# Two-layer hybrid block: differential attention, mLSTM and spatially gated MLP

A Trainium2 kernel in Tile, and a series of changes to it. Each change is traced through the code, then its result is given.

Each `project` call takes the next entry of `UNITS`, splits its weight columns into high and low float32r pieces, and accumulates three matmuls per piece into each of four PSUM tiles of tag `pj`, which a `consumer` then evacuates. Every `un.mm` call ends in `tick`, which runs functions queued by `later` when they fall due and then, once `clock["next"]` is reached, lets `pump` advance the first generator in `bg`, so attention, mLSTM and transposes are interleaved with projections. Large tiles live in the single-slot tags of pool `big`, smaller ones in `wk`; a slot passes to the next tile of its tag after the last access to the tile that holds it. `tc.manual_schedule` lists all five engines, so each takes its instructions in the order in which the code issues them. The Trainium skill, page "DMA: Bandwidth & Descriptors", adds that a DMA's wait is made on the issuing sequencer, so a `gpsimd` load that waits holds up Pool.

## The inputs

The reference program's inputs, by name, type and shape:

~~~text
x: float32 [1, 512, 1024]
l0_pre_g: float32 [1024]
l0_w_in: float32 [1024, 8200]
l0_b_igate: float32 [4]
l0_b_fgate: float32 [4]
l0_conv_w: float32 [4, 1024]
l0_conv_b: float32 [1024]
l0_lambda_q1: float32 [64]
l0_lambda_k1: float32 [64]
l0_lambda_q2: float32 [64]
l0_lambda_k2: float32 [64]
l0_da_head_g: float32 [128]
l0_ml_head_g: float32 [256]
l0_w_out: float32 [2048, 1024]
l0_post_g: float32 [1024]
l1_pre_g: float32 [1024]
l1_w_in: float32 [1024, 6144]
l1_sg_norm_g: float32 [2048]
l1_w_spatial: float32 [8, 128, 128]
l1_b_spatial: float32 [8, 128]
l1_w_out: float32 [2048, 1024]
l1_post_g: float32 [1024]
~~~

## The kernel

This version passes the check below.

~~~python
from concourse import bass as _bass
from concourse import mybir as _my
from concourse.masks import make_identity
F32 = _my.dt.float32
F32R = _my.dt.float32r
BF16 = _my.dt.bfloat16
AF = _my.ActivationFunctionType
ALU = _my.AluOpType
AX = _my.AxisListType
P = 128
T = 512
NT = T // P
D = 1024
ND = D // P
EPS = 1e-6
LAM_INIT = 0.8 - 0.6 * 1.0
NEG = -3.0e38
WARM = 13
WARM2 = 4
WB = 9
ATT = (4, 4, 5, 5)
MLS = 3
G1 = 2
YW, YS = 8, 3
R1, R2, R3 = 4, 5, 4
AHEAD = 7
DA_Q, DA_K, DA_V, DA_Z = 0, 1024, 2048, 3072
ML_QK, ML_V, ML_I, ML_O, ML_Z = 4096, 5120, 6144, 6152, 7176
C_DAG, C_MLG, C_CW, C_CB, C_SG, C_N = 0, 1, 3, 35, 43, 59
def hybrid_kernel(tc, x, pre_g0, w_in0, b_ig, b_fg, conv_w, conv_b, lq1, lk1, lq2, lk2,
                  da_g, ml_g, w_out0, post_g0, pre_g1, w_in1, sg_g, w_sp, b_sp, w_out1,
                  post_g1, out):
    nc = tc.nc
    x = x[0]
    out = out[0]
    PSUM = _bass.MemoryType.PSUM
    from contextlib import ExitStack
    with ExitStack() as ctx:
        big = ctx.enter_context(tc.tile_pool(name="big", bufs=1))
        wk = ctx.enter_context(tc.tile_pool(name="wk", bufs=1))
        ps = ctx.enter_context(tc.tile_pool(name="ps", bufs=1, space=PSUM))
        dr = ctx.enter_context(tc.tile_pool(name="dr", bufs=1, space=_bass.MemoryType.DRAM))
        def slot(tag, name, dtype=F32, shape=(P, 4, 512)):
            return big.tile(list(shape), dtype, name=name, tag=tag)
        def pst(tag, name):
            return ps.tile([P, 512], F32, name=name, tag=tag, bufs=2 if tag == "s" else 1)
        def st(n, name):
            return wk.tile([P, n], F32, name=name, tag=f"st{n}", bufs=6)
        ident = wk.tile([P, P], F32, name="ident")
        make_identity(nc, ident)
        tri = wk.tile([P, P], F32, name="tri")
        nc.gpsimd.memset(tri, 0.0)
        nc.gpsimd.affine_select(out=tri, in_=tri, pattern=[[-1, P]], compare_op=ALU.is_ge,
                                fill=NEG, base=0, channel_multiplier=1)
        ones = wk.tile([P, P], F32, name="ones")
        nc.vector.memset(ones, 1.0)
        mhalf = wk.tile([P, 8], F32, name="mhalf")
        nc.vector.memset(mhalf, -0.5)
        def rstd_of(dst, ssum, n, k):
            nc.vector.tensor_scalar(dst, ssum, 1.0 / n, EPS, ALU.mult, ALU.add)
            nc.gpsimd.tensor_tensor(dst, dst, mhalf[:, :k], ALU.pow)
        xt = {}
        def load_x(i, engs):
            xt[i] = wk.tile([P, 2, 512], F32, name=f"x{i}", tag="p", bufs=2)
            for hf in range(2):
                engs[hf].dma_start(xt[i][:, hf, :],
                                   x[i * P:(i + 1) * P, hf * 512:(hf + 1) * 512])
        rows = wk.tile([P, P], F32, name="rows", tag="sz", bufs=2)
        v8 = lambda a, k: a.rearrange("(k p) -> k p", k=k)
        nc.scalar.preload_act_table(AF.Square)
        xt[0] = wk.tile([P, 2, 512], F32, name="x0", tag="p", bufs=2)
        nc.sync.dma_start(xt[0], x[0:P, :].rearrange("p (h d) -> p h d", h=2))
        gb0 = wk.tile([P, D], F32, name="gb0", tag="pg")
        nc.sync.dma_start(gb0, pre_g0.partition_broadcast(P))
        g0 = [gb0[:, :512], gb0[:, 512:]]
        warm = wk.tile([P, 512], BF16, name="warm", tag="aT", bufs=2)
        nc.vector.memset(warm, 0.0)
        wps = pst("t", "wps")
        def warm_up(n):
            for _ in range(n):
                nc.tensor.matmul(wps, lhsT=warm[:, :P], rhs=warm, start=True, stop=True)
        warm_up(WARM)
        cols = wk.tile([P, C_N], F32, name="cols")
        dag = wk.tile([P, 1], F32, name="dag")
        def load_rows():
            for r, k, a in ((C_DAG, 1, v8(da_g, 1)),
                            (C_MLG, 2, v8(ml_g, 2)),
                            (C_CW, 32, conv_w.rearrange("j (k p) -> (j k) p", k=8)),
                            (C_CB, 8, v8(conv_b, 8)), (C_SG, 16, v8(sg_g, 16))):
                nc.sync.dma_start(rows[r:r + k, :], a)
        def other_cols():
            cps = pst("t", "cps1")
            nc.tensor.transpose(cps[:, :C_N], rows[:C_N, :], ident[:C_N, :C_N])
            nc.vector.tensor_copy(cols, cps[:, :C_N])
            nc.vector.tensor_scalar(dag, cols[:, C_DAG:C_DAG + 1], 1.0 - LAM_INIT, None, ALU.mult)
        def col(i):
            return cols[:, i:i + 1]
        up = lambda n: list(range(n))
        kmap = [g * 4 + b for g in (0, 2, 3, 1) for b in range(4)]
        UNITS = ([(w_in0, c, up(8)) for c in
                  (ML_V, ML_QK + 512, ML_QK, ML_V + 512, DA_V, DA_K, DA_Q, DA_V + 512, ML_O,
                   DA_K + 512, DA_Q + 512, ML_O + 512, DA_Z, ML_Z, ML_Z + 512, DA_Z + 512)]
                 + [(w_out0, c, kmap) for c in (0, 512)]
                 + [(w_in1, 2048 + 512 * j, up(8)) for j in range(4)]
                 + [(w_in1, o + 512 * j, up(8)) for j in range(4) for o in (0, 4096)]
                 + [(w_out1, c, up(16)) for c in (0, 512)])
        STREAM = [(u, n) for u, (_, _, ks) in enumerate(UNITS) for n in range(len(ks))]
        on_pool = set()
        pieces = {}
        state = {"next": 0, "raw": None, "unit": 0}
        def load_raw(u, n):
            w, c0, ks = UNITS[u]
            raw = wk.tile([P, 2, 512], F32, name=f"raw{u}_{n}", tag="raw", bufs=3)
            nc.sync.dma_start(raw, w[ks[n] * P:(ks[n] + 2) * P, c0:c0 + 512]
                              .rearrange("(k p) n -> p k n", p=P))
            state["raw"] = raw
        def split_next():
            if state["next"] >= len(STREAM):
                return
            u, n = STREAM[state["next"]]
            state["next"] += 1
            if n % 2 == 0:
                load_raw(u, n)
            raw = state["raw"]
            wh = wk.tile([P, 512], F32R, name=f"wh{u}_{n}", tag="wh", bufs=WB)
            wl = wk.tile([P, 512], F32R, name=f"wl{u}_{n}", tag="wl", bufs=WB)
            nc.scalar.copy(wh, raw[:, n % 2, :])
            eng = nc.gpsimd if (u, n) in on_pool else nc.vector
            eng.tensor_tensor(wl, raw[:, n % 2, :], wh, ALU.subtract)
            pieces[u, n] = (wh, wl)
        def need(g):
            while state["next"] < min(g, len(STREAM)):
                split_next()
        clock = {"t": 0, "due": [], "next": 0}
        bg = []
        def later(dt, fn):
            clock["due"].append((clock["t"] + dt, fn))
        def tick():
            clock["t"] += 1
            due = clock["due"]
            clock["due"] = [d for d in due if d[0] > clock["t"]]
            for t, fn in due:
                if t <= clock["t"]:
                    fn()
            if bg and clock["t"] >= clock["next"]:
                pump()
        class Unit:
            def __init__(self, kind, ah, al):
                self.u = state["unit"]
                state["unit"] += 1
                self.kind, self.ah, self.al = kind, ah, al
                self.ks = UNITS[self.u][2]
                self.base = STREAM.index((self.u, 0))
                self.outs = None
            def mm(self, i, n):
                need(self.base + n + 1)
                if self.outs is None:
                    self.outs = [ps.tile([P, 512], F32, name=f"pj{self.u}_{m}", tag="pj", bufs=4)
                                 for m in range(4)]
                wh, wl = pieces[self.u, n]
                a_h, a_l = self.ah(self.ks[n]), self.al(self.ks[n])
                sl = slice(i * P, (i + 1) * P)
                if self.kind == "nat":
                    ops = ((a_h[:, sl], wh), (a_h[:, sl], wl), (a_l[:, sl], wh))
                else:
                    ops = ((wh[:, sl], a_h), (wh[:, sl], a_l), (wl[:, sl], a_h))
                for m, (a, b) in enumerate(ops):
                    nc.tensor.matmul(self.outs[i], lhsT=a, rhs=b, start=(n == 0 and m == 0),
                                     stop=(n == len(self.ks) - 1 and m == 2))
                tick()
        def project(kind, ah, al, consumer, tail=2):
            un = Unit(kind, ah, al)
            nk = len(un.ks)
            for n in range(0, nk - tail, 2):
                for i in range(4):
                    un.mm(i, n)
                    un.mm(i, n + 1)
                    if i % 2 == 0:
                        need(min(un.base + n + AHEAD + i // 2, un.base + max(n + AHEAD, nk) + 9))
            for i in range(4):
                for n in range(nk - tail, nk):
                    un.mm(i, n)
                    if tail > 2:
                        need(un.base + nk - tail + WB + (n - nk + tail if i == 3 else 0))
                if tail == 2 and i % 2 == 0:
                    need(un.base + nk - 2 + AHEAD + i // 2)
                consumer(i, un.outs[i])
        def norm_transpose(i, xns, hT, lT, hf, nm):
            b = pst("s", f"xnT{i}{hf}_{nm}")
            for k in range(4):
                nc.tensor.transpose(b[:, k * P:(k + 1) * P], xns[:, hf, k * P:(k + 1) * P], ident)
            o_h = hT[hf][:, :, i * P:(i + 1) * P]
            src = b[:].rearrange("p (k t) -> p k t", k=4)
            nc.scalar.copy(o_h, src)
            nc.vector.tensor_tensor(lT[hf][:, :, i * P:(i + 1) * P], src, o_h, ALU.subtract)
        def sumsq(dst, src, n=512):
            junk = wk.tile([P, 1024], BF16, name="junk", tag="junk", bufs=1)
            nc.scalar.activation(junk[:, :n], src, AF.Square, accum_out=dst)
        hT = [slot(f"H{k}", f"hT{k}", F32R) for k in range(2)]
        lT = [slot(f"H{k + 2}", f"lT{k}", F32R) for k in range(2)]
        def stats0(i):
            ss = st(1, f"ss_{i}")
            sumsq(ss, xt[i][:].rearrange("p h d -> p (h d)"), 1024)
            rs = st(1, f"rs{i}_a")
            rstd_of(rs, ss, D, 1)
            return rs
        def scale0(i, rs):
            xn = wk.tile([P, 2, 512], F32, name=f"xn{i}_a", tag="mt", bufs=2)
            for hf in range(2):
                nc.vector.scalar_tensor_tensor(xn[:, hf, :], xt[i][:, hf, :], rs, g0[hf],
                                               ALU.mult, ALU.mult)
            return xn
        ah0 = lambda k: hT[k // 4][:, k % 4, :]
        al0 = lambda k: lT[k // 4][:, k % 4, :]
        def new_mv(p):
            t = slot(f"W{p}", f"mv{p}", F32, (P, 4, 2, 258))
            nc.gpsimd.memset(t[:, :, :, 256:258], 1.0)
            return t
        mv = [new_mv(0)]
        def mlv_consumer(p):
            def f(i, o):
                nc.scalar.copy(mv[p][:, i, :, 0:256], o[:].rearrange("p (h d) -> p h d", h=2))
            return f
        on_pool.update((n // 8, n % 8) for n in (1, 3, 5, 7, 9, 11, 13, 15))
        on_pool.update((18, n) for n in (1, 3, 5, 7))
        un0 = Unit("nat", ah0, al0)
        c0_ = mlv_consumer(0)
        xn = scale0(0, stats0(0))
        norm_transpose(0, xn, hT, lT, 0, 0)
        need(1)
        load_x(1, (nc.sync, nc.sync))
        warm_up(2)
        norm_transpose(0, xn, hT, lT, 1, 0)
        need(4)
        warm_up(WARM2)
        for i in range(NT):
            for n in range(8):
                un0.mm(i, n)
                if i == 0:
                    need(n + 4 if n < 5 else 8)
                else:
                    need(un0.base + 8 + (1 if i < 3 else n - 1))
                if i + 1 < NT:
                    if n == 0:
                        rs = stats0(i + 1)
                    if n == 3:
                        xn = scale0(i + 1, rs)
                        if i + 2 < NT:
                            load_x(i + 2, (nc.sync, nc.sync))
                    if n == 5:
                        norm_transpose(i + 1, xn, hT, lT, 0, 0)
                    if n == 7:
                        norm_transpose(i + 1, xn, hT, lT, 1, 0)
                    if i == 2 and n == 2:
                        load_rows()
            c0_(i, un0.outs[i])
        other_cols()
        N0 = slot("N0", "n0misc", F32, (P, 2048))
        wif = wk.tile([P, 8, 8], F32, name="wif")
        nc.sync.dma_start(wif, w_in0[:, ML_I:ML_I + 8].rearrange("(k p) g -> p k g", p=P))
        bif = wk.tile([P, 8], F32, name="bif")
        nc.sync.dma_start(bif[:, 0:4], b_ig.partition_broadcast(P))
        nc.sync.dma_start(bif[:, 4:8], b_fg.partition_broadcast(P))
        lv = wk.tile([P, 4, 64], F32, name="lv", tag="aT", bufs=2)
        for n, a in enumerate((lq1, lk1, lq2, lk2)):
            nc.sync.dma_start(lv[:, n, :], a.partition_broadcast(P))
        gi = wk.tile([P, 16], F32, name="gi")
        xf = wk.tile([P, 16], F32, name="xf")
        rw = N0[:16, 1100:1100 + 6 * P].rearrange("p (a b) -> p a b", a=6)
        igr, bcum, rr, cm, negM, lenm = (rw[:, a, :] for a in range(6))
        nMb = slot("B0", "nMb")
        mpb = wk.tile([P, 33], F32, name="mpb")
        decay = wk.tile([P, 16], F32, name="decay")
        rcol = wk.tile([P, 16], F32, name="rcol")
        enm = wk.tile([P, 16], F32, name="enm")
        wcol = wk.tile([P, 16], F32, name="wcol")
        lam = wk.tile([P, 1], F32, name="lam")
        def gates():
            wifs = wk.tile([P, 8, 16], F32R, name="wifs")
            nc.scalar.copy(wifs[:, :, 0:8], wif)
            nc.vector.tensor_tensor(wifs[:, :, 8:16], wif, wifs[:, :, 0:8], ALU.subtract)
            fold = wk.tile([16, 8], F32, name="fold")
            nc.vector.tensor_tensor(fold, ident[:16, 0:8], ident[:16, 8:16], ALU.add)
            gT = pst("s", "gT")
            for k in range(8):
                for n, b in enumerate((ah0, al0)):
                    nc.tensor.matmul(gT[:16, :], lhsT=wifs[:, k, :], rhs=b(k),
                                     start=(k == 0 and n == 0), stop=(k == 7 and n == 1))
            grow = N0[:16, 0:512]
            nc.vector.tensor_copy(grow, gT[:16, :])
            yield
            gps = pst("s", "gps")
            for c in range(4):
                nc.tensor.matmul(gps[:, c * 8:c * 8 + 8], lhsT=grow[:, c * P:(c + 1) * P],
                                 rhs=fold, start=True, stop=True)
            gview = gps[:, 0:32].rearrange("p (c g) -> p c g", c=4)
            for dst, o in ((gi, 0), (xf, 4)):
                nc.vector.tensor_tensor(dst[:].rearrange("p (c h) -> p c h", c=4),
                                        gview[:, :, o:o + 4],
                                        bif[:, o:o + 4].unsqueeze(1).to_broadcast([P, 4, 4]),
                                        ALU.add)
            ee = st(16, "ee")
            nc.vector.tensor_scalar(ee, xf, -1.0, None, ALU.mult)
            nc.vector.tensor_tensor(ee, ee, xf, ALU.min)
            nc.scalar.activation(ee, ee, AF.Exp)
            sa = st(16, "sa")
            nc.vector.tensor_scalar(sa, ee, 2.0, None, ALU.add)
            nc.vector.reciprocal(sa, sa)
            nc.vector.tensor_tensor(sa, sa, ee, ALU.mult)
            s2_ = st(16, "s2_")
            nc.vector.tensor_tensor(s2_, sa, sa, ALU.mult)
            acc = st(16, "acc")
            nc.vector.tensor_scalar(acc, s2_, 2.0 / 19, None, ALU.mult)
            for o in (17, 15, 13, 11, 9, 7, 5, 3):
                nc.vector.scalar_tensor_tensor(acc, acc, 2.0 / o, s2_, ALU.add, ALU.mult)
            nc.vector.scalar_tensor_tensor(acc, acc, 2.0, sa, ALU.add, ALU.mult)
            lf = st(16, "lf")
            nc.vector.scalar_tensor_tensor(lf, xf, 0.0, acc, ALU.min, ALU.subtract)
            ldot = st(2, "ldot")
            for n in range(2):
                nc.vector.tensor_tensor(lv[:, 2 * n, :], lv[:, 2 * n, :], lv[:, 2 * n + 1, :],
                                        ALU.mult)
                nc.vector.tensor_reduce(ldot[:, n:n + 1], lv[:, 2 * n, :], axis=AX.X, op=ALU.add)
            nc.scalar.activation(ldot, ldot, AF.Exp)
            nc.vector.tensor_scalar(lam, ldot[:, 0:1], ldot[:, 1:2], LAM_INIT, ALU.subtract, ALU.add)
            yield
            yield
            rps = pst("s", "rps")
            nc.tensor.transpose(rps[:16, 0:P], gi, ident)
            nc.tensor.transpose(rps[:16, P:2 * P], lf, ident)
            nc.vector.tensor_copy(igr, rps[:16, 0:P])
            nc.vector.tensor_copy(cm, rps[:16, P:2 * P])
            nc.vector.tensor_tensor_scan(bcum, ones[:16, :], cm, 0.0, ALU.mult, ALU.add)
            nc.vector.tensor_tensor(rr, igr, bcum, ALU.subtract)
            zrow = wk.tile([16, P], F32, name="zrow")
            nc.vector.memset(zrow, 0.0)
            nc.vector.tensor_tensor_scan(cm, zrow, rr, NEG, ALU.add, ALU.max)
            yield
            cp2 = pst("s", "cp2")
            nc.tensor.transpose(cp2[:1, 0:16], bcum[:, P - 1:P], ident[:16, :16])
            nc.tensor.transpose(cp2[:1, 16:32], cm[:, P - 1:P], ident[:16, :16])
            blR = wk.tile([1, 32], F32, name="blR")
            nc.vector.tensor_copy(blR, cp2[:1, 0:32])
            mrow = wk.tile([1, 32], F32, name="mrow")
            nc.vector.memset(mrow, 0.0)
            for c in range(4):
                nc.vector.tensor_tensor(mrow[:, 16 + 4 * c:20 + 4 * c], mrow[:, 4 * c:4 * c + 4],
                                        blR[:, 16 + 4 * c:20 + 4 * c], ALU.max)
                if c < 3:
                    nc.vector.tensor_tensor(mrow[:, 4 * c + 4:4 * c + 8],
                                            mrow[:, 16 + 4 * c:20 + 4 * c],
                                            blR[:, 4 * c:4 * c + 4], ALU.add)
            yield
            mps = pst("s", "mps")
            nc.tensor.matmul(mps[:, 0:32], lhsT=ones[0:1, :], rhs=mrow, start=True, stop=True)
            nc.tensor.matmul(mps[:16, 32:33], lhsT=mrow[:, 0:16], rhs=ones[0:1, 0:1],
                             start=True, stop=True)
            nc.vector.tensor_copy(mpb[:, 0:32], mps[:, 0:32])
            nc.vector.tensor_copy(mpb[:16, 32:33], mps[:16, 32:33])
            nc.vector.tensor_tensor(decay, mpb[:, 0:16], mpb[:, 16:32], ALU.subtract)
            nc.scalar.activation(decay, decay, AF.Exp)
            nc.vector.tensor_scalar(negM, cm, mpb[:16, 32:33], -1.0, ALU.max, ALU.mult)
            nc.vector.tensor_tensor(lenm, negM, bcum, ALU.subtract)
            scr = dr.tile([16, P], F32, name="scr")
            nc.gpsimd.dma_start(scr, negM)
            nc.gpsimd.dma_start(nMb[:].rearrange("p a b -> p (a b)"),
                                scr[:].rearrange("j l -> (j l)").partition_broadcast(P))
            yield
            tps = pst("s", "tps")
            nc.tensor.transpose(tps[:, 0:16], rr, ident[:16, :16])
            nc.tensor.transpose(tps[:, 16:32], lenm, ident[:16, :16])
            nc.vector.tensor_copy(rcol, tps[:, 0:16])
            nc.scalar.activation(enm, tps[:, 16:32], AF.Exp)
            nc.vector.tensor_tensor(wcol, rcol, mpb[:, 16:32], ALU.subtract)
            nc.scalar.activation(wcol, wcol, AF.Exp)
            yield
        def pump():
            while bg:
                try:
                    clock["next"] = clock["t"] + (next(bg[0]) or 4)
                    break
                except StopIteration:
                    bg.pop(0)
        def drain(g):
            while g in bg:
                pump()
        mq = slot("M0", "mq")
        mk = slot("M1", "mk")
        xp = slot("W1", "xp", F32, (P, 4, 516))
        nc.gpsimd.memset(xp[:, :, 0:3], 0.0)
        def conv_in(i, o):
            nc.scalar.copy(xp[:, i, 3:515], o)
        def conv(dst, blk0, scale):
            for i in range(4):
                b = blk0 + i
                t = wk.tile([P, 512], F32, name=f"cv{b}", tag="tm", bufs=2)
                nc.vector.tensor_scalar(t, xp[:, i, 0:512], col(C_CW + b), None, ALU.mult)
                for j in range(1, 4):
                    nc.vector.scalar_tensor_tensor(t, xp[:, i, j:j + 512], col(C_CW + j * 8 + b), t,
                                                   ALU.mult, ALU.add)
                nc.scalar.activation(dst[:, i, :], t, AF.Silu, bias=col(C_CB + b))
                if scale is not None:
                    nc.gpsimd.tensor_scalar(dst[:, i, :], dst[:, i, :], scale, None, ALU.mult)
                yield
        gg = gates()
        bg.append(gg)
        project("tr", ah0, al0, conv_in)
        drain(gg)
        ck = conv(mk, 4, None)
        bg.append(ck)
        project("tr", ah0, al0, conv_in)
        drain(ck)
        cq = conv(mq, 0, P ** -0.5)
        bg.append(cq)
        mv.append(None)
        def mlv2(i, o):
            if i == 0:
                drain(cq)
                mv[1] = new_mv(1)
            mlv_consumer(1)(i, o)
        project("nat", ah0, al0, mlv2)
        Cst = N0[:, 0:1032].rearrange("p (h d) -> p h d", h=4)
        def ml_a(c, h):
            cs = slice(c * P, (c + 1) * P)
            j = c * 4 + h
            mt = wk.tile([P, 5, P], F32, name=f"mt{j}", tag="mt", bufs=2)
            b = pst("s", f"mS{j}")
            nm = nMb[:, c, h * P:(h + 1) * P]
            nc.tensor.matmul(b[:, 0:P], lhsT=mk[:, h, cs], rhs=mq[:, h, cs], start=True, stop=True)
            if c < 3:
                nc.tensor.transpose(b[:, 2 * P:3 * P], mk[:, h, cs], ident)
            nc.vector.tensor_scalar(mt[:, 0, :], nm, rcol[:, j:j + 1], 0.0,
                                    ALU.add, ALU.min)
            nc.scalar.activation(mt[:, 0, :], mt[:, 0, :], AF.Exp)
            nc.gpsimd.affine_select(out=mt[:, 1, :], in_=mt[:, 0, :], pattern=[[1, P]],
                                    compare_op=ALU.is_ge, fill=0.0, base=0, channel_multiplier=-1)
            if c > 0:
                nc.scalar.activation(mt[:, 2, :], nm, AF.Exp, bias=mpb[:, j:j + 1])
                nc.gpsimd.tensor_tensor(mt[:, 3, :], mt[:, 2, :], mq[:, h, cs], ALU.mult)
            if c < 3:
                nc.scalar.activation(mt[:, 4, :], b[:, 2 * P:3 * P], AF.Copy, scale=wcol[:, j:j + 1])
            return mt, b
        def ml_a2(mt, b):
            nc.vector.tensor_tensor(mt[:, 0, :], b[:, 0:P], mt[:, 1, :], ALU.mult)
        def ml_b(c, h, mt):
            j = c * 4 + h
            va = mv[h // 2][:, c, h % 2, :]
            o = pst("o", f"mN{j}")
            nc.tensor.matmul(o[:, 0:258], lhsT=mt[:, 0, :], rhs=va, start=True, stop=(c == 0))
            if c > 0:
                nc.tensor.matmul(o[:, 0:258], lhsT=mt[:, 3, :], rhs=Cst[:, h, :],
                                 start=False, stop=True)
            if c < 3:
                u = pst("t", f"mU{j}")
                nc.tensor.matmul(u[:, 0:258], lhsT=mt[:, 4, :], rhs=va, start=True, stop=True)
                if c == 0:
                    nc.vector.tensor_copy(Cst[:, h, :], u[:, 0:258])
                else:
                    nc.vector.scalar_tensor_tensor(Cst[:, h, :], Cst[:, h, :], decay[:, j:j + 1],
                                                   u[:, 0:258], ALU.mult, ALU.add)
            dn = st(1, f"dn{j}")
            nc.vector.tensor_scalar(dn, o[:, 256:257], -1.0, enm[:, j:j + 1], ALU.mult, ALU.max)
            nc.vector.tensor_tensor(dn, o[:, 256:257], dn, ALU.max)
            nc.vector.reciprocal(dn, dn)
            nc.vector.tensor_scalar(va[:, 0:256], o[:, 0:256], dn, None, ALU.mult)
        def mlstm():
            items = [(c, h) for c in range(4) for h in range(4)]
            mts = {}
            for n in range(len(items) + 2):
                if 0 <= n - 1 < len(items):
                    ml_a2(*mts[n - 1])
                if n >= 2:
                    ml_b(*items[n - 2], mts.pop(n - 2)[0])
                if n < len(items):
                    mts[n] = ml_a(*items[n])
                yield MLS
        dq, dk, dv = {}, {}, {}
        def copy_consumer(dst, scale=None):
            def f(i, o):
                if scale is None:
                    nc.scalar.copy(dst[:, i, :], o)
                else:
                    nc.scalar.activation(dst[:, i, :], o, AF.Copy, scale=scale)
            return f
        def da_v(p):
            dv[p] = slot(f"V{p}", f"dv{p}")
            project("nat", ah0, al0, copy_consumer(dv[p]))
        LO, HI = slice(0, 64), slice(64, 128)
        def da_k(p, tags):
            def f(i, o):
                if i == 0:
                    if p == 1:
                        drain(ga0)
                    dk[p] = [slot(t, f"{n}{p}", F32R) for t, n in zip(tags, ("ka", "kb", "kl"))]
                ka, kb, kl = dk[p]
                nc.scalar.copy(ka[LO, i, :], o[LO, :])
                nc.scalar.copy(kb[HI, i, :], o[HI, :])
                nc.vector.tensor_tensor(kl[LO, i, :], o[LO, :], ka[LO, i, :], ALU.subtract)
                nc.vector.tensor_tensor(kl[HI, i, :], o[HI, :], kb[HI, i, :], ALU.subtract)
                nc.gpsimd.tensor_copy(ka[HI, i, :], ka[LO, i, :])
                nc.gpsimd.tensor_copy(kb[LO, i, :], kb[HI, i, :])
            project("tr", ah0, al0, f)
        def da_q(p, tags):
            qa, qb = (slot(t, f"{n}{p}", F32R) for t, n in zip(tags, ("qa", "qb")))
            dq[p] = (qa, qb)
            def f(i, o):
                nc.scalar.activation(qa[LO, i, :], o[LO, :], AF.Copy, scale=0.125)
                nc.scalar.activation(qb[HI, i, :], o[HI, :], AF.Copy, scale=0.125)
                nc.vector.scalar_tensor_tensor(qa[HI, i, :], o[LO, :], 0.125, qa[LO, i, :],
                                               ALU.mult, ALU.subtract)
                nc.vector.scalar_tensor_tensor(qb[LO, i, :], o[HI, :], 0.125, qb[HI, i, :],
                                               ALU.mult, ALU.subtract)
            project("tr", ah0, al0, f)
        def att_a(p, h, i):
            nk = (i + 1) * P
            nm = f"{p}{h}{i}"
            sm = st(4, f"sm{nm}")
            nmx = st(2, f"nm{nm}")
            pr = wk.tile([P, 2, 512], F32, name=f"p{nm}", tag="p", bufs=2)
            n2 = max(nk, 256)
            for c in range(2):
                cc = (LO, HI)[c]
                s = pst("s", f"sc{nm}{c}")
                qs = dq[p][c][:, h, i * P:(i + 1) * P]
                nc.tensor.matmul(s[:, :n2], lhsT=qs, rhs=dk[p][c][:, h, 0:n2],
                                 start=True, stop=False)
                nc.tensor.matmul(s[:, :n2], lhsT=qs[cc, :], rhs=dk[p][2][cc, h, 0:n2],
                                 start=False, stop=True)
                nc.vector.tensor_tensor(s[:, i * P:nk], s[:, i * P:nk], tri, ALU.add)
                nc.vector.reduce_max(nmx[:, c:c + 1], s[:, :nk], axis=AX.X, negate=True)
                nc.scalar.activation(pr[:, c, :nk], s[:, :nk], AF.Exp, bias=nmx[:, c:c + 1],
                                     accum_out=sm[:, c:c + 1])
            return pr, sm, nk
        def att_a2(pr, sm, nk):
            nc.vector.reciprocal(sm[:, 2:4], sm[:, 0:2])
            nc.vector.tensor_tensor(sm[:, 3:4], sm[:, 3:4], lam, ALU.mult)
            nc.vector.tensor_scalar(pr[:, 1, :nk], pr[:, 1, :nk], sm[:, 3:4], None, ALU.mult)
            nc.vector.scalar_tensor_tensor(pr[:, 0, :nk], pr[:, 0, :nk], sm[:, 2:3], pr[:, 1, :nk],
                                           ALU.mult, ALU.subtract)
        def att_b(p, h, i, pr):
            nk = (i + 1) * P
            nm = f"{p}{h}{i}"
            tp = pst("t", f"at{nm}")
            for kb in range(i + 1):
                nc.tensor.transpose(tp[:, kb * P:(kb + 1) * P], pr[:, 0, kb * P:(kb + 1) * P], ident)
            aT = wk.tile([P, 512], F32, name=f"aT{nm}", tag="aT", bufs=2)
            nc.scalar.copy(aT[:, :nk], tp[:, :nk])
            return aT
        ao = {}
        def att_c(p, h, i, aT):
            if i == 3:
                ao[p, h] = pst("o", f"ao{p}{h}")
            o = ao[p, h]
            for kb in range(i + 1):
                nc.tensor.matmul(o[:, i * P:(i + 1) * P], lhsT=aT[:, kb * P:(kb + 1) * P],
                                 rhs=dv[p][:, kb, h * P:(h + 1) * P],
                                 start=(kb == 0), stop=(kb == i))
        def head_norm(p, h):
            o = ao.pop((p, h))
            od = dv[p][:, :, h * P:(h + 1) * P]
            nc.scalar.copy(od, o[:].rearrange("p (i d) -> p i d", i=4))
            yield
            am = st(4, f"am{p}{h}")
            nc.vector.tensor_reduce(am, od, axis=AX.X, op=ALU.max, apply_absolute_value=True)
            b, nb, f, lim, g1, g2, ss = (wk.tile([P, 4], F32, name=f"{n}{p}{h}", tag="hn" + n, bufs=2)
                                         for n in "bnflgks")
            gp = nc.gpsimd
            gp.tensor_scalar(b, am, 2.0 ** 60, None, ALU.is_le)
            gp.tensor_scalar(f, b, 2.0 ** -70, None, ALU.max)
            gp.tensor_scalar(lim, b, 3.0e38, 2.0 ** -12, ALU.mult, ALU.max)
            gp.tensor_scalar(nb, am, 2.0 ** 60, None, ALU.is_gt)
            gp.tensor_scalar(g2, nb, 2.0 ** 33, 1.0, ALU.mult, ALU.max)
            gp.tensor_scalar(g1, nb, 2.0 ** 100, 2.0 ** -7, ALU.mult, ALU.max)
            yield
            for i in range(4):
                junk = wk.tile([P, 1024], BF16, name="junk", tag="junk", bufs=1)
                nc.scalar.activation(junk[:, :P], od[:, i, :], AF.Square, scale=f[:, i:i + 1],
                                     accum_out=ss[:, i:i + 1])
            yield
            nc.vector.tensor_tensor(nb, ss, lim, ALU.is_le)
            nc.vector.tensor_tensor(ss, ss, lim, ALU.min)
            gp.tensor_tensor(ss, ss, g1, ALU.mult)
            gp.tensor_tensor(ss, ss, g2, ALU.mult)
            gp.tensor_scalar(ss, ss, EPS, None, ALU.add)
            gp.tensor_tensor(ss, ss, mhalf[:, :4], ALU.pow)
            gp.tensor_tensor(ss, ss, nb, ALU.mult)
            gp.tensor_tensor(od, od, ss[:].unsqueeze(2).to_broadcast([P, 4, P]), ALU.mult)
            yield
        def attention(p):
            items = [(h, i) for h in range(4) for i in (3, 2, 1, 0)]
            pr, aT, todo = {}, {}, set()
            def second(n):
                if n in todo:
                    todo.remove(n)
                    att_a2(*pr[n])
            for n in range(len(items) + 3):
                if 0 <= n - 3 < len(items):
                    att_c(p, *items[n - 3], aT.pop(n - 3))
                    if items[n - 3][1] == 0:
                        g = head_norm(p, items[n - 3][0])
                        next(g)
                        later(2, lambda g=g: next(g))
                        later(5, lambda g=g: next(g))
                        later(9, lambda g=g: next(g))
                if 0 <= n - 2 < len(items):
                    second(n - 2)
                    aT[n - 2] = att_b(p, *items[n - 2], pr.pop(n - 2)[0])
                if n < len(items):
                    pr[n] = att_a(p, *items[n])
                    todo.add(n)
                    later(3, lambda n=n: second(n))
                yield ATT[items[n][1]] if n < len(items) else 4
        yh, yl = {}, {}
        def transpose_y(e, srcs, g, dst_h, dst_l):
            b = pst("t", f"yT{e}")
            for i in range(4):
                nc.tensor.transpose(b[:, i * P:(i + 1) * P], srcs[i], ident)
            nc.scalar.activation(dst_h, b, AF.Copy, scale=g)
            nc.vector.scalar_tensor_tensor(dst_l, b, g, dst_h, ALU.mult, ALU.subtract)
        sgs = []
        def sigmoid(name, o, use):
            n = len(sgs) % 4
            if n < 2:
                sz = wk.tile([P, 512], F32, name=name, tag="sz", bufs=2)
            else:
                sz = (wk.tile([P, D], F32, name=name, tag="pg") if n == 2 else sgs[-1])
            sgs.append(sz)
            if n >= 2:
                sz = sz[:, (n - 2) * 512:(n - 1) * 512]
            nc.scalar.activation(sz, o, AF.Exp, scale=-1.0)
            s4 = sz[:, :].rearrange("p (a b) -> p a b", a=4)
            nc.gpsimd.tensor_tensor(s4, s4, ones[:].unsqueeze(1).to_broadcast([P, 4, P]), ALU.add)
            def f():
                nc.vector.reciprocal(sz, sz)
                use(sz)
            later(G1, f)
        def da_z(p, slots):
            def f(i, o):
                v = dv[p][:, i, :]
                nc.vector.tensor_tensor(v, o, v, ALU.mult)
                sigmoid(f"dz{p}{i}", o, lambda sz: nc.gpsimd.tensor_tensor(v, v, sz, ALU.mult))
            project("nat", ah0, al0, f)
            yh[p] = slot(slots[0], f"yh{p}", F32R)
            yl[p] = slot(slots[1], f"yl{p}", F32R)
            def g():
                yield YW
                for b in range(4):
                    transpose_y(4 * p + b, [dv[p][:, i, b * P:(b + 1) * P] for i in range(4)], dag,
                                yh[p][:, b, :], yl[p][:, b, :])
                    yield YS
            return g()
        mrs = {}
        def ml_o(p):
            ss = wk.tile([P, 4, 2], F32, name=f"mss{p}")
            def f(i, o):
                v = mv[p][:, i, :, 0:256]
                sigmoid(f"mo{p}{i}", o, lambda sz: nc.gpsimd.tensor_tensor(
                    v, v, sz[:, :].rearrange("p (h d) -> p h d", h=2), ALU.mult))
                def squares():
                    for h in range(2):
                        sumsq(ss[:, i, h:h + 1], mv[p][:, i, h, 0:256], 256)
                    if i == 3:
                        s8 = ss[:].rearrange("p i h -> p (i h)")
                        rstd_of(s8, s8, 256, 8)
                later(G1 + 6, squares)
            project("nat", ah0, al0, f)
            mrs[p] = ss
        def ml_z(p, slots, before=lambda: None):
            def f(i, o):
                for h in range(2):
                    v = mv[p][:, i, h, 0:256]
                    nc.vector.scalar_tensor_tensor(v, o[:, h * 256:(h + 1) * 256],
                                                   mrs[p][:, i, h:h + 1], v, ALU.mult, ALU.mult)
                v2 = mv[p][:, i, :, 0:256]
                sigmoid(f"mz{p}{i}", o, lambda sz: nc.gpsimd.tensor_tensor(
                    v2, v2, sz[:, :].rearrange("p (h d) -> p h d", h=2), ALU.mult))
            project("nat", ah0, al0, f)
            before()
            yh[2 + p] = slot(slots[0], f"yh{2 + p}", F32R)
            yl[2 + p] = slot(slots[1], f"yl{2 + p}", F32R)
            def g():
                yield YW
                for b in range(4):
                    h, q = b // 2, b % 2
                    transpose_y(8 + 4 * p + b,
                                [mv[p][:, i, h, q * P:(q + 1) * P] for i in range(4)],
                                col(C_MLG + q), yh[2 + p][:, b, :], yl[2 + p][:, b, :])
                    yield YS
            return g()
        gm = mlstm()
        bg.append(gm)
        da_v(0)
        da_k(0, ("A0", "A1", "B1"))
        drain(gm)
        da_q(0, ("B0", "N0"))
        ga0 = attention(0)
        bg.append(ga0)
        da_v(1)
        ml_o(0)
        da_k(1, ("M0", "M1", "B1"))
        da_q(1, ("B0", "N0"))
        ga1 = attention(1)
        bg.append(ga1)
        ml_o(1)
        bg.insert(0, da_z(0, ("A0", "A1")))
        bg.insert(0, ml_z(0, ("M0", "M1"), lambda: drain(ga1)))
        bg.insert(0, ml_z(1, ("V0", "W0")))
        gz = da_z(1, ("B0", "B1"))
        bg.append(gz)
        def out_project(layer, ah, al, post_g, h1, done, y0tag):
            gbs = []
            def load_g():
                gbs.append(wk.tile([P, D], F32, name=f"pg{layer}", tag="pg"))
                nc.gpsimd.dma_start(gbs[0], post_g.partition_broadcast(P))
            later(12, load_g)
            y0 = slot(y0tag, f"y0_{layer}")
            sp = wk.tile([P, 4, 2], F32, name=f"sp{layer}")
            def f0(i, o):
                sumsq(sp[:, i, 0:1], o)
                nc.vector.tensor_scalar(sp[:, i, 0:1], sp[:, i, 0:1], 1.0 / D, EPS, ALU.mult, ALU.add)
                nc.vector.tensor_tensor(y0[:, i, :], o, gbs[0][:, 0:512], ALU.mult)
            def f1(i, o):
                sumsq(sp[:, i, 1:2], o)
                y1 = wk.tile([P, 2, 512], F32, name=f"pt{layer}{i}", tag="p", bufs=2)
                nc.vector.tensor_tensor(y1[:, 1, :], o, gbs[0][:, 512:1024], ALU.mult)
                rs = st(1, f"pr{layer}{i}")
                nc.vector.tensor_scalar(rs, sp[:, i, 1:2], 1.0 / D, sp[:, i, 0:1], ALU.mult, ALU.add)
                nc.gpsimd.tensor_tensor(rs, rs, mhalf[:, :1], ALU.pow)
                def residual():
                    for hf, src in ((0, y0[:, i, :]), (1, y1[:, 1, :])):
                        hsl = h1(i, hf)
                        nc.vector.scalar_tensor_tensor(hsl, src, rs, hsl, ALU.mult, ALU.add)
                        if layer == 1:
                            nc.sync.dma_start(out[i * P:(i + 1) * P, hf * 512:(hf + 1) * 512], hsl)
                    done(i)
                if layer == 1 and i == 3:
                    residual()
                else:
                    later(R1, residual)
            project("nat", ah, al, f0)
            project("nat", ah, al, f1, tail=8)
        h1t = []
        def h1(i, hf):
            return h1t[i // 2][:, 2 * (i % 2) + hf, :]
        def load_h1():
            for t, n in (("W1", "h1a"), ("V1", "h1b")):
                h1t.append(slot(t, n))
                for i in range(2):
                    r0 = (2 * len(h1t) - 2 + i) * P
                    nc.gpsimd.dma_start(h1t[-1][:, 2 * i:2 * i + 2, :],
                                        x[r0:r0 + P, :].rearrange("p (h d) -> p h d", h=2))
            yield
        bg.append(load_h1())
        hT1 = [slot(f"H{k}", f"hT1{k}", F32R) for k in range(2)]
        lT1 = [slot(f"H{k + 2}", f"lT1{k}", F32R) for k in range(2)]
        g1 = []
        for hf in range(2):
            g1.append(wk.tile([P, 512], F32, name=f"g1{hf}", tag="aT", bufs=2))
            nc.gpsimd.dma_start(g1[hf], pre_g1[hf * 512:(hf + 1) * 512].partition_broadcast(P))
        def next_norm(i):
            ss = st(1, f"ts_{i}")
            sumsq(ss, h1t[i // 2][:, 2 * (i % 2):2 * (i % 2) + 2, :].rearrange("p h d -> p (h d)"), 1024)
            rs = st(1, f"rs{i}_b")
            rstd_of(rs, ss, D, 1)
            def f():
                xn = wk.tile([P, 2, 512], F32, name=f"xn{i}_b", tag="mt", bufs=2)
                for hf in range(2):
                    nc.vector.scalar_tensor_tensor(xn[:, hf, :], h1(i, hf), rs, g1[hf],
                                                   ALU.mult, ALU.mult)
                later(R3, lambda: norm_transpose(i, xn, hT1, lT1, 0, 1))
                later(R3 + 1, lambda: norm_transpose(i, xn, hT1, lT1, 1, 1))
            later(R2, f)
        out_project(0, lambda k: yh[k // 4][:, k % 4, :], lambda k: yl[k // 4][:, k % 4, :],
                    post_g0, h1, next_norm, "N0")
        ah1 = lambda k: hT1[k // 4][:, k % 4, :]
        al1 = lambda k: lT1[k // 4][:, k % 4, :]
        sv = wk.tile([P, 4, 4], F32, name="sv")
        v1 = []
        for j in range(4):
            vt = slot(("A0", "A1", "M0", "M1")[j], f"v1_{j}")
            v1.append(vt)
            def fv(i, o, vt=vt, j=j):
                nc.scalar.activation(vt[:, i, :], o, AF.Gelu_apprx_tanh)
                sumsq(sv[:, i, j:j + 1], vt[:, i, :])
            if j > 0:
                project("nat", ah1, al1, fv)
                continue
            un = Unit("nat", ah1, al1)
            for i in range(NT):
                for k in range(8):
                    un.mm(i, k)
                    need(un.base + 9 + (k if i == 3 else 0))
                fv(i, un.outs[i])
        wmT = wk.tile([P, 8, P], F32, name="wmT", tag="mt", bufs=2)
        bsp = wk.tile([P, 8, P], F32, name="bsp", tag="mt", bufs=2)
        nc.gpsimd.dma_start(bsp[:].rearrange("p g t -> p (g t)"),
                            b_sp.rearrange("g t -> (g t)").partition_broadcast(P))
        def spatial_weights(q):
            wr = wk.tile([P, 4, P], F32, name=f"wr{q}", tag="aT", bufs=2)
            nc.gpsimd.dma_start(wr, w_sp[4 * q:4 * q + 4].rearrange("g t s -> t g s"))
            def turn():
                b = pst("t", f"wT{q}")
                for g in range(4):
                    nc.tensor.transpose(b[:, g * P:(g + 1) * P], wr[:, g, :], ident)
                half = wmT[:, 4 * q:4 * q + 4, :]
                nc.vector.tensor_copy(half, b[:].rearrange("p (g t) -> p g t", g=4))
                nc.gpsimd.affine_select(out=half, in_=half, pattern=[[0, 4], [1, P]],
                                        compare_op=ALU.is_ge, fill=0.0, base=0,
                                        channel_multiplier=-1)
            later(24 + 4 * q, turn)
        spatial_weights(0)
        spatial_weights(1)
        rv = wk.tile([P, 4], F32, name="rv")
        nc.vector.tensor_reduce(rv, sv, axis=AX.X, op=ALU.add)
        rstd_of(rv, rv, 2048, 4)
        for j in range(4):
            for i in range(4):
                nc.vector.tensor_scalar(v1[j][:, i, :], v1[j][:, i, :], rv[:, i:i + 1], None, ALU.mult)
        y1h, y1l = [], []
        for j in range(4):
            gus = []
            def fu(i, o, j=j, gus=gus):
                if i % 2 == 0:
                    gus.append(wk.tile([P, 2, 512], F32, name=f"gu{j}{i}", tag="p", bufs=2))
                nc.scalar.activation(gus[-1][:, i % 2, :], o, AF.Gelu_apprx_tanh)
            project("tr", ah1, al1, fu)
            tg = (("B0", "B1"), ("V0", "W0"), ("N0", "A0"), ("A1", "M0"))[j]
            y1h.append(slot(tg[0], f"y1h{j}", F32R))
            y1l.append(slot(tg[1], f"y1l{j}", F32R))
            def fz(i, o, j=j, gus=gus):
                sz = wk.tile([P, 512], F32, name=f"sz{j}{i}", tag="sz", bufs=2)
                nc.scalar.activation(sz, o, AF.Silu)
                nc.gpsimd.tensor_tensor(sz, gus[i // 2][:, i % 2, :], sz, ALU.mult)
                s = pst("s", f"vs{j}{i}")
                g = 2 * j + i // 2
                for c in range(4):
                    nc.tensor.matmul(s[:, c * P:(c + 1) * P], lhsT=v1[j][:, c, i * P:(i + 1) * P],
                                     rhs=wmT[:, g, :], start=True, stop=True)
                t = wk.tile([P, 512], F32, name=f"vt{j}{i}", tag="tm", bufs=2)
                nc.vector.scalar_tensor_tensor(
                    t[:].rearrange("p (c t) -> p c t", c=4), s[:].rearrange("p (c t) -> p c t", c=4),
                    col(C_SG + 4 * j + i), bsp[:, g, :].unsqueeze(1).to_broadcast([P, 4, P]),
                    ALU.mult, ALU.add)
                nc.vector.tensor_tensor(t, t, sz, ALU.mult)
                nc.scalar.copy(y1h[j][:, i, :], t)
                nc.vector.tensor_tensor(y1l[j][:, i, :], t, y1h[j][:, i, :], ALU.subtract)
            project("tr", ah1, al1, fz)
        out_project(1, lambda k: y1h[k // 4][:, k % 4, :], lambda k: y1l[k // 4][:, k % 4, :],
                    post_g1, h1, lambda i: None, "M1")
_INS = ['x', 'l0_pre_g', 'l0_w_in', 'l0_b_igate', 'l0_b_fgate', 'l0_conv_w', 'l0_conv_b',
        'l0_lambda_q1', 'l0_lambda_k1', 'l0_lambda_q2', 'l0_lambda_k2', 'l0_da_head_g',
        'l0_ml_head_g', 'l0_w_out', 'l0_post_g', 'l1_pre_g', 'l1_w_in', 'l1_sg_norm_g',
        'l1_w_spatial', 'l1_b_spatial', 'l1_w_out', 'l1_post_g']
_OUTS = [((1, 512, 1024), 'float32')]
def kernel(**inputs):
    import numpy as _np
    import concourse.bacc as _bacc
    import concourse.tile as _tile
    from concourse import mybir as _mybir
    from concourse.bass_utils import run_bass_kernel_spmd as _run
    nc = _bacc.Bacc("TRN2", target_bir_lowering=False, num_devices=1)
    arrays, args = {}, []
    for name in _INS:
        a = _np.ascontiguousarray(inputs[name])
        arrays[f"in_{name}_dram"] = a
        args.append(nc.dram_tensor(f"in_{name}_dram", a.shape, _mybir.dt.from_np(a.dtype), kind="ExternalInput").ap())
    for i, (shape, dtype) in enumerate(_OUTS):
        dt = _mybir.dt.from_np(_np.dtype(dtype))
        args.append(nc.dram_tensor(f"out_{i}_dram", shape, dt, kind="ExternalOutput").ap())
    with _tile.TileContext(nc) as tc:
        with tc.manual_schedule(engines={_mybir.EngineType.PE, _mybir.EngineType.Activation,
                                        _mybir.EngineType.DVE, _mybir.EngineType.Pool,
                                        _mybir.EngineType.SP}):
            hybrid_kernel(tc, *args)
    r = _run(nc, [arrays], core_ids=[0])
    got = tuple(r.results[0][f"out_{i}_dram"] for i in range(len(_OUTS)))
    return got[0]
~~~

## The check

Each version is built for the chip and then run in the instruction-level simulator with its race detector on. The run must end, and the outputs must be finite and agree with the reference within bounds. A version can fail by a data race (a PSUM bank conflict among them), a semaphore race, a deadlock, NaN or inf, wrong values, a read of memory that it has not written, or a refusal by the build. The simulator fills memory that was never written with NaN and refuses most reads of bytes that still belong to an earlier tile. Tile gives a tile its slot at its first write; tiles of one tag take their slots in the order in which the code first writes them, while other ready work may be reordered; a deadlock over slots is found when the kernel is built.

## Change 1, to the kernel above

~~~diff
--- before.py
+++ after.py
@@ -708,21 +708,18 @@
         gz = da_z(1, ("B0", "B1"))
         bg.append(gz)
         def out_project(layer, ah, al, post_g, h1, done, y0tag):
-            gbs = []
-            def load_g():
-                gbs.append(wk.tile([P, D], F32, name=f"pg{layer}", tag="pg"))
-                nc.gpsimd.dma_start(gbs[0], post_g.partition_broadcast(P))
-            later(12, load_g)
+            gb = wk.tile([P, D], F32, name=f"pg{layer}", tag="pg")
+            nc.gpsimd.dma_start(gb, post_g.partition_broadcast(P))
             y0 = slot(y0tag, f"y0_{layer}")
             sp = wk.tile([P, 4, 2], F32, name=f"sp{layer}")
             def f0(i, o):
                 sumsq(sp[:, i, 0:1], o)
                 nc.vector.tensor_scalar(sp[:, i, 0:1], sp[:, i, 0:1], 1.0 / D, EPS, ALU.mult, ALU.add)
-                nc.vector.tensor_tensor(y0[:, i, :], o, gbs[0][:, 0:512], ALU.mult)
+                nc.vector.tensor_tensor(y0[:, i, :], o, gb[:, 0:512], ALU.mult)
             def f1(i, o):
                 sumsq(sp[:, i, 1:2], o)
                 y1 = wk.tile([P, 2, 512], F32, name=f"pt{layer}{i}", tag="p", bufs=2)
-                nc.vector.tensor_tensor(y1[:, 1, :], o, gbs[0][:, 512:1024], ALU.mult)
+                nc.vector.tensor_tensor(y1[:, 1, :], o, gb[:, 512:1024], ALU.mult)
                 rs = st(1, f"pr{layer}{i}")
                 nc.vector.tensor_scalar(rs, sp[:, i, 1:2], 1.0 / D, sp[:, i, 0:1], ALU.mult, ALU.add)
                 nc.gpsimd.tensor_tensor(rs, rs, mhalf[:, :1], ALU.pow)
~~~

The change makes `out_project` allocate its `pg` tile `gb` and start the `post_g` DMA at the call, instead of through `later(12, load_g)`. Two things are to be checked: whether every access to the last `sigmoid` tile in tag `pg`, the deferred `f` included, is issued before `gb` is first written, and whether layer 1's load of `gb` follows layer 0's last read of its own.

`sigmoid` takes a `pg` tile at `n == 2` and reuses its second half at `n == 3`. Each caller makes four calls, so `da_z(1)`'s tile serves `i` = 2 and 3. `wk` has `bufs=1`, which gives `pg` one slot. For `i` = 3, `later(G1, f)` sets `f` two ticks ahead, and `consumer(i, un.outs[i])` is the last act of `project`, so no tick falls before `out_project(0, ...)`. That call now issues `nc.gpsimd.dma_start(gb, ...)` first. Only the second `un.mm` afterwards runs `f`, with its reciprocal and its Pool multiply into `v`.

The circle is closed. The DMA needs the one `pg` slot; the `da_z(1)` tile keeps it until the Pool multiply has read it; the multiply stands behind the DMA on Pool. `gz`'s transposes need that product, so PE stops too, and the Sync loads of unit 16 halt with `raw`'s three slots full.

Layer 0's four reads of `gb[:, 512:1024]` are all issued before `out_project(1, ...)` is called, so the second place holds. The build deadlocks on layer 0's `pg` load.

Verdict: it deadlocks.

Result: the version deadlocked.

~~~text
DeadlockException: Deadlock detected!
Tile pg0_4517 (needed by I-4518, InstDMACopy from kernel.py::712) is waiting for a slot of tag 'pg' of pool 'wk' (bufs=1); all of that tag's slots are held by dz12_4493.
Tile raw16_14_4703 (needed by I-4704, InstDMACopy from kernel.py::114) is waiting for a slot of tag 'raw' of pool 'wk' (bufs=3); all of that tag's slots are held by raw16_10_4629, raw16_12_4669, raw16_8_4574.
If the tiles on a line above must be live at the same time, raise bufs= for their tag or give some of them another tag.
  line 867, in kernel: with _tile.TileContext(nc) as tc:
~~~

## Change 2, to the kernel above

This one passes the check and is taken as given; a later change starts from it.

~~~diff
--- before.py
+++ after.py
@@ -655,7 +655,7 @@
             def f(i, o):
                 v = mv[p][:, i, :, 0:256]
                 sigmoid(f"mo{p}{i}", o, lambda sz: nc.gpsimd.tensor_tensor(
-                    v, v, sz[:, :].rearrange("p (h d) -> p h d", h=2), ALU.mult))
+                    v, v, sz[:].rearrange("p (h d) -> p h d", h=2), ALU.mult))
                 def squares():
                     for h in range(2):
                         sumsq(ss[:, i, h:h + 1], mv[p][:, i, h, 0:256], 256)
@@ -673,7 +673,7 @@
                                                    mrs[p][:, i, h:h + 1], v, ALU.mult, ALU.mult)
                 v2 = mv[p][:, i, :, 0:256]
                 sigmoid(f"mz{p}{i}", o, lambda sz: nc.gpsimd.tensor_tensor(
-                    v2, v2, sz[:, :].rearrange("p (h d) -> p h d", h=2), ALU.mult))
+                    v2, v2, sz[:].rearrange("p (h d) -> p h d", h=2), ALU.mult))
             project("nat", ah0, al0, f)
             before()
             yh[2 + p] = slot(slots[0], f"yh{2 + p}", F32R)
~~~

## Change 3, to the kernel above

~~~diff
--- before.py
+++ after.py
@@ -739,18 +739,12 @@
                     later(R1, residual)
             project("nat", ah, al, f0)
             project("nat", ah, al, f1, tail=8)
-        h1t = []
+        h1t = [slot("W1", "h1a"), slot("V1", "h1b")]
         def h1(i, hf):
             return h1t[i // 2][:, 2 * (i % 2) + hf, :]
-        def load_h1():
-            for t, n in (("W1", "h1a"), ("V1", "h1b")):
-                h1t.append(slot(t, n))
-                for i in range(2):
-                    r0 = (2 * len(h1t) - 2 + i) * P
-                    nc.gpsimd.dma_start(h1t[-1][:, 2 * i:2 * i + 2, :],
-                                        x[r0:r0 + P, :].rearrange("p (h d) -> p h d", h=2))
-            yield
-        bg.append(load_h1())
+        for i in range(NT):
+            nc.gpsimd.dma_start(h1t[i // 2][:, 2 * (i % 2):2 * (i % 2) + 2, :],
+                                x[i * P:(i + 1) * P, :].rearrange("p (h d) -> p h d", h=2))
         hT1 = [slot(f"H{k}", f"hT1{k}", F32R) for k in range(2)]
         lT1 = [slot(f"H{k + 2}", f"lT1{k}", F32R) for k in range(2)]
         g1 = []
~~~

The change allocates `h1a` and `h1b` and issues the four DMAs of `x` into them at once, instead of queueing `load_h1` on `bg`. Two things are to be checked: whether all reads of `mv[1]` in `W1` by `ml_z(1)`'s generator are issued before `h1a` is written, and whether all accesses to `dv[1]` in `V1`, by `gz` and the deferred `sigmoid` work, are issued before `h1b` is written.

`ml_z(1)`'s generator stands at the front of `bg` while `da_z(1)`'s projection makes 8 × 4 = 32 `un.mm` calls, one tick each. It reaches `yield YW` in tick 1, and its four `transpose_y` calls fall in ticks 9, 12, 15 and 18. The last multiply into `mv[1]` comes from `f` in tick 2. Every access to `W1` is therefore issued ahead of the loads into `h1a`, and that place holds.

`gz` has only been appended: none of its 16 transposes of `dv[1]` is issued. The last `sigmoid` call's `f` is due two ticks later, and no tick comes before `out_project(0, ...)`. The new loop runs at once, and its third DMA, `i` = 2, is the first write of `h1b`.

`big` has `bufs=1`, so that DMA waits on Pool for `dv[1]` to leave `V1`. `dv[1]` leaves after `gz`'s transposes; each group of four reads row block 3; that block waits for `f`'s Pool multiply; the multiply is behind the DMA on Pool. PE then stops at those transposes, `raw`'s three slots stay full, and the build deadlocks.

Verdict: it deadlocks.

Result: the version deadlocked.

~~~text
DeadlockException: Deadlock detected!
Tile h1b_4510 (needed by I-4513, InstDMACopy from kernel.py::746) is waiting for a slot of tag 'V1' of pool 'big' (bufs=1); all of that tag's slots are held by dv1_1805.
Tile raw16_14_4703 (needed by I-4704, InstDMACopy from kernel.py::114) is waiting for a slot of tag 'raw' of pool 'wk' (bufs=3); all of that tag's slots are held by raw16_10_4635, raw16_12_4669, raw16_8_4578.
If the tiles on a line above must be live at the same time, raise bufs= for their tag or give some of them another tag.
  line 864, in kernel: with _tile.TileContext(nc) as tc:
~~~

## Change 4, on top of change 2

~~~diff
--- before.py
+++ after.py
@@ -20,6 +20,7 @@
 WB = 9
 ATT = (4, 4, 5, 5)
 MLS = 3
+SZ = 3
 G1 = 2
 YW, YS = 8, 3
 R1, R2, R3 = 4, 5, 4
@@ -65,7 +66,7 @@
             for hf in range(2):
                 engs[hf].dma_start(xt[i][:, hf, :],
                                    x[i * P:(i + 1) * P, hf * 512:(hf + 1) * 512])
-        rows = wk.tile([P, P], F32, name="rows", tag="sz", bufs=2)
+        rows = wk.tile([P, P], F32, name="rows", tag="sz", bufs=SZ)
         v8 = lambda a, k: a.rearrange("(k p) -> k p", k=k)
         nc.scalar.preload_act_table(AF.Square)
         xt[0] = wk.tile([P, 2, 512], F32, name="x0", tag="p", bufs=2)
@@ -617,19 +618,12 @@
                 nc.tensor.transpose(b[:, i * P:(i + 1) * P], srcs[i], ident)
             nc.scalar.activation(dst_h, b, AF.Copy, scale=g)
             nc.vector.scalar_tensor_tensor(dst_l, b, g, dst_h, ALU.mult, ALU.subtract)
-        sgs = []
         def sigmoid(name, o, use):
-            n = len(sgs) % 4
-            if n < 2:
-                sz = wk.tile([P, 512], F32, name=name, tag="sz", bufs=2)
-            else:
-                sz = (wk.tile([P, D], F32, name=name, tag="pg") if n == 2 else sgs[-1])
-            sgs.append(sz)
-            if n >= 2:
-                sz = sz[:, (n - 2) * 512:(n - 1) * 512]
+            sz = wk.tile([P, 512], F32, name=name, tag="sz", bufs=SZ)
             nc.scalar.activation(sz, o, AF.Exp, scale=-1.0)
-            s4 = sz[:, :].rearrange("p (a b) -> p a b", a=4)
-            nc.gpsimd.tensor_tensor(s4, s4, ones[:].unsqueeze(1).to_broadcast([P, 4, P]), ALU.add)
+            nc.gpsimd.tensor_tensor(sz[:].rearrange("p (a b) -> p a b", a=4),
+                                    sz[:].rearrange("p (a b) -> p a b", a=4),
+                                    ones[:].unsqueeze(1).to_broadcast([P, 4, P]), ALU.add)
             def f():
                 nc.vector.reciprocal(sz, sz)
                 use(sz)
@@ -708,21 +702,18 @@
         gz = da_z(1, ("B0", "B1"))
         bg.append(gz)
         def out_project(layer, ah, al, post_g, h1, done, y0tag):
-            gbs = []
-            def load_g():
-                gbs.append(wk.tile([P, D], F32, name=f"pg{layer}", tag="pg"))
-                nc.gpsimd.dma_start(gbs[0], post_g.partition_broadcast(P))
-            later(12, load_g)
+            gb = wk.tile([P, D], F32, name=f"pg{layer}", tag="pg")
+            nc.gpsimd.dma_start(gb, post_g.partition_broadcast(P))
             y0 = slot(y0tag, f"y0_{layer}")
             sp = wk.tile([P, 4, 2], F32, name=f"sp{layer}")
             def f0(i, o):
                 sumsq(sp[:, i, 0:1], o)
                 nc.vector.tensor_scalar(sp[:, i, 0:1], sp[:, i, 0:1], 1.0 / D, EPS, ALU.mult, ALU.add)
-                nc.vector.tensor_tensor(y0[:, i, :], o, gbs[0][:, 0:512], ALU.mult)
+                nc.vector.tensor_tensor(y0[:, i, :], o, gb[:, 0:512], ALU.mult)
             def f1(i, o):
                 sumsq(sp[:, i, 1:2], o)
                 y1 = wk.tile([P, 2, 512], F32, name=f"pt{layer}{i}", tag="p", bufs=2)
-                nc.vector.tensor_tensor(y1[:, 1, :], o, gbs[0][:, 512:1024], ALU.mult)
+                nc.vector.tensor_tensor(y1[:, 1, :], o, gb[:, 512:1024], ALU.mult)
                 rs = st(1, f"pr{layer}{i}")
                 nc.vector.tensor_scalar(rs, sp[:, i, 1:2], 1.0 / D, sp[:, i, 0:1], ALU.mult, ALU.add)
                 nc.gpsimd.tensor_tensor(rs, rs, mhalf[:, :1], ALU.pow)
@@ -739,18 +730,12 @@
                     later(R1, residual)
             project("nat", ah, al, f0)
             project("nat", ah, al, f1, tail=8)
-        h1t = []
+        h1t = [slot("W1", "h1a"), slot("V1", "h1b")]
         def h1(i, hf):
             return h1t[i // 2][:, 2 * (i % 2) + hf, :]
-        def load_h1():
-            for t, n in (("W1", "h1a"), ("V1", "h1b")):
-                h1t.append(slot(t, n))
-                for i in range(2):
-                    r0 = (2 * len(h1t) - 2 + i) * P
-                    nc.gpsimd.dma_start(h1t[-1][:, 2 * i:2 * i + 2, :],
-                                        x[r0:r0 + P, :].rearrange("p (h d) -> p h d", h=2))
-            yield
-        bg.append(load_h1())
+        for i in range(NT):
+            nc.gpsimd.dma_start(h1t[i // 2][:, 2 * (i % 2):2 * (i % 2) + 2, :],
+                                x[i * P:(i + 1) * P, :].rearrange("p (h d) -> p h d", h=2))
         hT1 = [slot(f"H{k}", f"hT1{k}", F32R) for k in range(2)]
         lT1 = [slot(f"H{k + 2}", f"lT1{k}", F32R) for k in range(2)]
         g1 = []
@@ -828,7 +813,7 @@
             y1h.append(slot(tg[0], f"y1h{j}", F32R))
             y1l.append(slot(tg[1], f"y1l{j}", F32R))
             def fz(i, o, j=j, gus=gus):
-                sz = wk.tile([P, 512], F32, name=f"sz{j}{i}", tag="sz", bufs=2)
+                sz = wk.tile([P, 512], F32, name=f"sz{j}{i}", tag="sz", bufs=SZ)
                 nc.scalar.activation(sz, o, AF.Silu)
                 nc.gpsimd.tensor_tensor(sz, gus[i // 2][:, i % 2, :], sz, ALU.mult)
                 s = pst("s", f"vs{j}{i}")
~~~

The change gives every `sigmoid` tile a slot of tag `sz`, now three deep, and issues the loads of `gb`, `h1a` and `h1b` directly. Two things are to be checked: whether each deferred `f` is issued before a later tile takes its `sz` slot, and whether `gz` and the deferred `sigmoid` work finish with `dv[1]` in `V1` before the DMA into `h1b` is issued.

Consumers that call `sigmoid` run two `un.mm` calls apart and `G1` is 2, so each `f` is issued before the next consumer takes a `sz` tile. One pending `f` against three slots holds.

`gz` is only appended when the loop loads `h1b`, so that `gpsimd` DMA waits for `dv[1]` in `V1`, while the last Pool multiply into `dv[1]` is issued behind it. That is a fault, a deadlock over `V1`, but slots are scheduled as `TileContext` exits. The pools must fit earlier, when `with ExitStack() as ctx:` closes.

Per partition, `big` holds 13 tags of 8,192 bytes and two of 8,256: 123,008. In `wk`, `wh` and `wl` take 18,432 each, `raw` 12,288, `p` and `mt` 8,192 each, `pg`, `aT` and `tm` 4,096 each, `junk` 2,048, and small tiles padded to 32 bytes 5,664. `sz` grows from 4,096 to 6,144, and `pg` stays for `gb0` and `gb`: 91,680. The sum is 214,688. The Trainium skill, page "SBUF — State Buffer", leaves about 208 KiB, 212,992 bytes. `wk` does not fit and the build refuses it.

Verdict: the build refuses it.

Result: the version was refused by the build.

~~~text
ValueError: Not enough space for pool "wk" with 89.53125 kb per partition, max_allocated=0 in MemoryType.SB. There was 87.71875 kb per partition left
  Pool allocated at kernel.py:41
  line 859, in kernel: hybrid_kernel(tc, *args)
  line 39, in hybrid_kernel: with ExitStack() as ctx:
~~~

## Change 5, to the kernel above

~~~diff
--- before.py
+++ after.py
@@ -643,11 +643,11 @@
             yh[p] = slot(slots[0], f"yh{p}", F32R)
             yl[p] = slot(slots[1], f"yl{p}", F32R)
             def g():
-                yield YW
+                yield 6
                 for b in range(4):
                     transpose_y(4 * p + b, [dv[p][:, i, b * P:(b + 1) * P] for i in range(4)], dag,
                                 yh[p][:, b, :], yl[p][:, b, :])
-                    yield YS
+                    yield
             return g()
         mrs = {}
         def ml_o(p):
~~~

The change makes `da_z`'s generator wait 6 ticks instead of `YW` before its first `transpose_y`, and the default 4 instead of `YS` after each. Two things are to be checked: whether the last `sigmoid`'s deferred `f` has updated `dv[p]` before the first `transpose_y` reads it, and whether `yh[1]`, `yl[1]` and `load_h1`'s tiles are written before `out_project` reads them.

`da_z` ends with consumer 3, whose `later(G1, f)` makes `f` due in the second tick of the next projection. The generator can at most reach `yield 6` in that projection's first tick, so its first `transpose_y` falls in tick 7 and `f` in tick 2. The reciprocal and the Pool multiply into `dv[p]` are issued five ticks ahead of the transposes that depend on them. For `p` = 0 the generator leaves `bg` in tick 23 of `ml_z(0)`'s 32; `ga1` goes on from there and `drain(ga1)` finishes it.

For `gz`, a bare `yield` gives `None` and `next(bg[0]) or 4` makes it 4, so `transpose_y` runs in ticks 7, 11, 15 and 19 of `out_project(0, ...)`. In tick 23 `gz` ends and the same `pump` runs `load_h1`, after every access to `mv[1]` and `dv[1]`.

`kmap` puts `yh[1]` and `yl[1]` at pieces 12 to 15, first used by `un.mm` call 49, after six pairs of eight calls. `h1` is first read in `residual`, during the second 64-tick projection. Both sets of tiles are written well before.

Verdict: it passes the check.

Result: the version passed the check.

## Change 6, to the kernel above

~~~diff
--- before.py
+++ after.py
@@ -708,21 +708,18 @@
         gz = da_z(1, ("B0", "B1"))
         bg.append(gz)
         def out_project(layer, ah, al, post_g, h1, done, y0tag):
-            gbs = []
-            def load_g():
-                gbs.append(wk.tile([P, D], F32, name=f"pg{layer}", tag="pg"))
-                nc.gpsimd.dma_start(gbs[0], post_g.partition_broadcast(P))
-            later(12, load_g)
+            gb = wk.tile([P, D], F32, name=f"pg{layer}", tag="pg")
+            nc.gpsimd.dma_start(gb, post_g.partition_broadcast(P))
             y0 = slot(y0tag, f"y0_{layer}")
             sp = wk.tile([P, 4, 2], F32, name=f"sp{layer}")
             def f0(i, o):
                 sumsq(sp[:, i, 0:1], o)
                 nc.vector.tensor_scalar(sp[:, i, 0:1], sp[:, i, 0:1], 1.0 / D, EPS, ALU.mult, ALU.add)
-                nc.vector.tensor_tensor(y0[:, i, :], o, gbs[0][:, 0:512], ALU.mult)
+                nc.vector.tensor_tensor(y0[:, i, :], o, gb[:, 0:512], ALU.mult)
             def f1(i, o):
                 sumsq(sp[:, i, 1:2], o)
                 y1 = wk.tile([P, 2, 512], F32, name=f"pt{layer}{i}", tag="p", bufs=2)
-                nc.vector.tensor_tensor(y1[:, 1, :], o, gbs[0][:, 512:1024], ALU.mult)
+                nc.vector.tensor_tensor(y1[:, 1, :], o, gb[:, 512:1024], ALU.mult)
                 rs = st(1, f"pr{layer}{i}")
                 nc.vector.tensor_scalar(rs, sp[:, i, 1:2], 1.0 / D, sp[:, i, 0:1], ALU.mult, ALU.add)
                 nc.gpsimd.tensor_tensor(rs, rs, mhalf[:, :1], ALU.pow)
@@ -739,18 +736,12 @@
                     later(R1, residual)
             project("nat", ah, al, f0)
             project("nat", ah, al, f1, tail=8)
-        h1t = []
+        h1t = [slot("W1", "h1a"), slot("V1", "h1b")]
         def h1(i, hf):
             return h1t[i // 2][:, 2 * (i % 2) + hf, :]
-        def load_h1():
-            for t, n in (("W1", "h1a"), ("V1", "h1b")):
-                h1t.append(slot(t, n))
-                for i in range(2):
-                    r0 = (2 * len(h1t) - 2 + i) * P
-                    nc.gpsimd.dma_start(h1t[-1][:, 2 * i:2 * i + 2, :],
-                                        x[r0:r0 + P, :].rearrange("p (h d) -> p h d", h=2))
-            yield
-        bg.append(load_h1())
+        for i in range(NT):
+            nc.gpsimd.dma_start(h1t[i // 2][:, 2 * (i % 2):2 * (i % 2) + 2, :],
+                                x[i * P:(i + 1) * P, :].rearrange("p (h d) -> p h d", h=2))
         hT1 = [slot(f"H{k}", f"hT1{k}", F32R) for k in range(2)]
         lT1 = [slot(f"H{k + 2}", f"lT1{k}", F32R) for k in range(2)]
         g1 = []
~~~

The change issues `out_project`'s `post_g` load into `gb` at the call, and the loads of `x` into `h1a` and `h1b` directly instead of through `bg`. Two things are to be checked: whether `gz`'s reads of `dv[1]` in `V1` are issued before `h1b` is written, and whether the last `sigmoid`'s deferred `f` on tag `pg` is issued before `gb` is written.

`bg.append(gz)` queues `da_z(1)`'s generator without advancing it, so its 16 transposes of `dv[1]` are still unissued. The next lines issue four `gpsimd` DMAs. The first two fill `h1a` in `W1`, whose last accesses to `mv[1]` went out during `da_z(1)`'s projection. The third is the first write of `h1b` in `V1`, one slot, held by `dv[1]`.

The fourth `sigmoid` call of `da_z(1)` left `f` due two ticks on, and the first tick comes inside `out_project(0, ...)`. Its Pool multiply into `dv[1][:, 3, :]` is thus behind the `h1b` DMA on Pool. `gz`'s transposes read block 3 in every group and wait for that multiply; `V1` is not free until they have read; the DMA waits for `V1`. The circle has no way out: PE halts at the transposes and unit 16's loads stop with `raw`'s three slots taken.

`gb` is a second fault: its DMA wants the one `pg` slot, which the same `f` must read first, and it too precedes `f` on Pool. It is issued after the `h1b` DMA, so Pool never reaches it and the deadlock shows at `h1b`.

Verdict: it deadlocks.

Result: the version deadlocked.

~~~text
DeadlockException: Deadlock detected!
Tile h1b_4510 (needed by I-4513, InstDMACopy from kernel.py::743) is waiting for a slot of tag 'V1' of pool 'big' (bufs=1); all of that tag's slots are held by dv1_1805.
Tile raw16_14_4703 (needed by I-4704, InstDMACopy from kernel.py::114) is waiting for a slot of tag 'raw' of pool 'wk' (bufs=3); all of that tag's slots are held by raw16_10_4635, raw16_12_4669, raw16_8_4580.
If the tiles on a line above must be live at the same time, raise bufs= for their tag or give some of them another tag.
  line 861, in kernel: with _tile.TileContext(nc) as tc:
~~~
